# A change to a kernel

A Trainium2 kernel in Tile. Each change is traced through the code before it is run; then its result is given, and at the end why.

## The inputs

From the reference program:

~~~python
D_MODEL = 1024
BATCH = 1
SEQ = 256
DEPTH = 1
D_MIX = D_MODEL
D_CONV = D_MIX // 2
CONV_GROUPS = 8
CONV_GROUP_DIM = D_CONV // CONV_GROUPS
CONV_WIDTH = 3
GDN_HEADS = 4
GDN_HEAD_DIM = (D_MIX - D_CONV) // GDN_HEADS
GDN_WIDTH = GDN_HEADS * GDN_HEAD_DIM
GDN_CONV_WIDTH = 4
GDN_CHUNK = 64
D_FF = 2816
NORM_EPS = 1e-6
D_IN_PROJ = 3 * D_CONV + 4 * GDN_WIDTH + 2 * GDN_HEADS
CONV_DIM = 1024
CONV_KERNEL = 31
N_HEADS = 8
QK_NOPE_DIM = 128
QK_ROPE_DIM = 64
V_HEAD_DIM = 128
Q_LORA_RANK = 384
KV_LORA_RANK = 256
ROPE_THETA = 10000.0
Q_BLOCK = 128
D_FF_2 = 4 * D_MODEL
N_BRANCHES = 2
EPS = 1e-6
IN_WIDTHS = (2 * CONV_DIM, Q_LORA_RANK, KV_LORA_RANK, QK_ROPE_DIM, N_BRANCHES * D_MODEL)
IN_DIM = sum(IN_WIDTHS)
IN_SPLIT = tuple(int(v) for v in np.cumsum(IN_WIDTHS)[:-1])
_drawn_inputs = setup_inputs
def setup_inputs(seed=0):
    out = dict(first_inputs(seed))
    for name, value in second_inputs(seed + 1).items():
        if name != "x":
            out[name + "_2"] = value
    return out
def setup_inputs(seed=0):
    import zlib
    import numpy as np
    out = dict(_drawn_inputs(seed))
    spreads = {}
    factors = {'gdn_A_log': 3.783,
     'gdn_dt_bias': 8.0,
     'gdn_out_norm': 3.848,
     'ffn2_norm': 3.378,
     'b_ada_2': 3.886,
     'g_pre_mix_2': 7.503,
     'g_post_mix_2': 8.0,
     'g_pre_mlp_2': 8.0,
     'g_post_mlp_2': 8.0,
     'conv_b_2': 52.902,
     'conv_norm_g_2': 7.974,
     'conv_norm_b_2': 64.0,
     'q_norm_g_2': 8.0,
     'kv_norm_g_2': 8.0}
    for name, (base, spread) in spreads.items():
        noise = np.random.default_rng([zlib.crc32(name.encode()), seed]).standard_normal(out[name].shape)
        drawn = base * np.exp(spread * noise) if base else spread * noise
        out[name] = __import__('jax').numpy.asarray(drawn.astype(out[name].dtype))
    for name, factor in factors.items():
        out[name] = (out[name] * factor).astype(out[name].dtype)
    return out
~~~

## The kernel

This version passes the check below. Parts that the changes do not touch are left out, as marked.

~~~python
from contextlib import ExitStack
import numpy as np
import concourse.bass as bass
import concourse.tile as tile
from concourse import mybir
from concourse._compat import with_exitstack
F32 = mybir.dt.float32
F32R = mybir.dt.float32r
I32 = mybir.dt.int32
AF = mybir.ActivationFunctionType
ALU = mybir.AluOpType
AX = mybir.AxisListType
D = 1024
EPS = 1e-6
# ... lines 15 to 20 left out
COFF = {}
# ... lines 22 to 36 left out
def make_const():
# ... lines 38 to 44 left out
    v = {
        "ident": r == s, "ind2": r // 64 == np.arange(2)[None, :], "ones": np.ones((128, 1)),
        "maskb": np.concatenate([np.zeros((128, 128)), np.where(r >= s, 0.0, -1e30)], 1),
        "eps": np.full((128, 1), EPS), "invf": np.tile(np.append(invf, 0.0), (128, 1)),
# ... lines 49 to 61 left out
def layout(inputs):
# ... lines 63 to 83 left out
    lat = w[:, 2048:2752].reshape(8, 128, 704).transpose(1, 0, 2)
# ... lines 85 to 101 left out
def block_kernel(ctx: ExitStack, tc: tile.TileContext, W: dict, out: bass.AP, dbg=None):
    nc = tc.nc
    V, S, P, G = nc.vector, nc.scalar, nc.tensor, nc.gpsimd
# ... lines 105 to 110 left out
    natp = pool("nat", 2)
# ... lines 112 to 121 left out
    def C(n):
        o, w = KOFF[n]
        return con[:, o:o + w]
    def col(n, i=0, w=1):
        o, _ = COFF[n]
        return cols[:, o + i:o + i + w]
    ident = C("ident")
    TS = [slice(0, 128), slice(128, 256)]
    HS = [slice(0, 512), slice(512, 1024)]
    def ps():
        return psp.tile([128, 512], F32, name="ps")
    def ph(t=128):
        return ps().rearrange("p (h t) -> p h t", t=t)
    def small(n):
        return sm.tile([128, 8], F32, name="sm")[:, :n]
    lo_eng = [V]
# ... lines 138 to 141 left out
    def weights(name, u):
# ... lines 143 to 146 left out
        S.copy(hi[:, :n], raw[:, :n])
        lo_eng.append(lo_eng.pop(0))
        lo_eng[-1].tensor_tensor(out=lo[:, :n], in0=raw[:, :n], in1=hi[:, :n].bitcast(F32), op=ALU.subtract)
        return hi, lo
    def mm3(o, whi, wlo, x, first=True, last=True, nat=False):
        xh, xl = x
        for i, (a, b) in enumerate(((whi, xh), (whi, xl), (wlo, xh))):
            l, r = (b, a) if nat else (a, b)
# ... lines 155 to 160 stand in the diff
        for b in range(nb // 256):
            p = ph(256)
            for n in range(2):
# ... lines 164 to 196 stand in the diff
    def acc4():
        return [[ps() for _ in range(2)] for _ in range(2)]
    def bcast_row(name):
        n = W[name].shape[1]
        r = rowp.tile([128, D], F32, name="row")
        nc.sync.dma_start(r[:, :n], W[name].to_broadcast([128, n]))
        return r
    def xt_tiles():
        return [xtp.tile([128, 8, 256], F32R, name="x" + n) for n in "hl"]
    def xt_list(x, n=8, k0=0):
        return [(x[0][:, k0 + k, :], x[1][:, k0 + k, :]) for k in range(n)]
    def transpose_split(xn, x, t, n=4, k0=0):
        p = ph()
        for k in range(n):
            P.transpose(p[:, k, :], xn[:, k * 128:(k + 1) * 128], ident)
        split(x[0][:, k0:k0 + n, TS[t]], x[1][:, k0:k0 + n, TS[t]], p[:, :n, :])
    def rstd_of(ss, n, mul):
        r = small(n)
        S.activation(r, ss, AF.Sqrt, scale=mul, bias=C("eps"))
        V.reciprocal(out=r, in_=r)
        return r
    def want_sqrt():
        S.activation(small(1), C("eps"), AF.Sqrt)
    def sumsq(src, junk):
        ss = small(1)
        S.activation(junk, src, AF.Square, accum_out=ss)
        return ss
    def norm_to(x, t, src, r, row, shift=None):
        xn = natp.tile([128, D], F32, name="nat")
        for n in range(2):
            s = HS[n]
# ... lines 228 to 234 stand in the diff
                                   op0=ALU.mult, op1=ALU.add)
    def rms(t):
        j = natp.tile([128, D], F32, name="nat")
        return rstd_of(sumsq(xs[t], j), 1, 1.0 / D)
    xs = []
    for t in range(2):
        a = cst.tile([128, D], F32, name=f"x{t}")
        nc.sync.dma_start(a, W["x"][t])
        xs.append(a)
    nc.scalar.dma_start(con, W["const"])
    row0 = bcast_row("ffn1_norm")
# ... lines 246 to 248 left out
    def ada_gen(pl, u0, u1):
# ... lines 250 to 252 left out
        for u in range(u0, u1):
            raw = load("ada", u, 2048)
            for i in range(2):
                j = pl.tile([128, D], F32, name="adaj")
                V.tensor_tensor_reduce(out=j, in0=raw[:, i * D:i * D + D], in1=crow, op0=ALU.mult, op1=ALU.add,
                                       scale=1.0, scalar=0.0, accum_out=mod[:, 2 * u + i:2 * u + i + 1])
# ... lines 259 to 261 left out
        V.tensor_tensor(out=mod, in0=mod, in1=col("b_ada_2", 0, 48), op=ALU.add)
# ... lines 263 to 266 left out
        for i, (g, o) in enumerate((("g_post_mix_2", 16), ("g_post_mlp_2", 40))):
            V.tensor_tensor(out=modc[:, 16 + i * 8:24 + i * 8], in0=mod[:, o:o + 8], in1=col(g, 0, 8), op=ALU.mult)
        for i, o in enumerate((0, 24)):
            V.tensor_copy(modc[:, 32 + i * 8:40 + i * 8], mod[:, o:o + 8])
        p = ps()
        P.transpose(p[:48, :128], modc, ident)
# ... lines 273 to 275 left out
        yield
    def mod_row(i):
# ... lines 278 to 296 stand in the diff
                    in_pair(j, t)
                    gh, gl = tiles()
                    split(gh, gl, t)
# ... lines 300 to 314 stand in the diff
                p = ps()
# ... lines 316 to 356 stand in the diff
    def hcol(a):
        return a.unsqueeze(2).to_broadcast([128, 4, 128])
    def mm4(lhs, rhs, tr=False, n=128):
        p = ph(n)
        for h in range(4):
            if tr:
                P.transpose(p[:, h, :], lhs(h), ident)
# ... lines 364 to 370 stand in the diff
        def mh(t=128):
            return m2.tile([128, 512], F32, name="m2").rearrange("p (h t) -> p h t", t=t)
# ... lines 373 to 383 left out
        zs = [mh() for _ in range(2)]
        ba = nar("ba", 8)
        def use_z(t, i, p):
            S.activation(zs[t][:, i * 2:i * 2 + 2, :], p[:, :256].rearrange("p (h d) -> p h d", d=128), AF.Silu)
# ... lines 388 to 394 stand in the diff
        Dn, DT = [mh(), mh()], [mh(), mh()]
        def decays():
            S.activation(beta, ba[:, :, 0:4], AF.Exp, scale=-1.0)
            V.tensor_scalar(out=beta, in0=beta, scalar1=1.0, scalar2=None, op0=ALU.add)
            V.reciprocal(out=beta, in_=beta)
            V.tensor_tensor(out=sp, in0=ba[:, :, 4:8], in1=sml[:, 4:8].unsqueeze(1).to_broadcast([128, 2, 4]), op=ALU.add)
            V.tensor_scalar(out=t0, in0=sp, scalar1=-1.0, scalar2=None, op0=ALU.mult)
            V.tensor_tensor(out=t0, in0=t0, in1=sp, op=ALU.max)
            S.activation(t0, t0, AF.Exp, scale=-1.0)
            V.tensor_scalar(out=t1, in0=t0, scalar1=1.0, scalar2=None, op0=ALU.add)
# ... lines 405 to 421 left out
            for c in range(2):
                p = mm4(lambda h: gc[:, c, h:h + 1].to_broadcast([128, 128]), lambda h: ident)
                for h in range(4):
                    g1 = gc[:, c, h:h + 1]
# ... lines 426 to 444 left out
        def padded():
            pd = padp.tile([128, 260], F32, name="pad")
            G.memset(pd[:, 0:3], 0.0)
            return pd
        qkv = {n: mxp.tile([128, 4, 256], F32, name="T" + n) for n in "kqv"}
        qT, kT, vT = qkv["q"], qkv["k"], qkv["v"]
        def qkv_fill(n):
            u0, w0 = {"k": (8, 4), "q": (6, 0), "v": (10, 8)}[n]
            for u in range(2):
                def use(b, p):
                    for i in range(2):
                        pd = padded()
                        S.copy(pd[:, 3:259], p[:, i, :])
# ... lines 458 to 484 stand in the diff
            yield
            for c in range(2):
                p = mm4(lambda h: kT[:, h, cs[c]], lambda h: kT[:, h, cs[c]])
                V.tensor_tensor(out=Dn[c], in0=p, in1=Dn[c], op=ALU.mult)
            yield
            for c in range(2):
                L = Dn[c]
                p = mm4(lambda h: L[:, h, :], None, True)
                x = mh()
                S.copy(x, p)
                Xm.append(x)
# ... lines 496 to 506 left out
            for l in range(1, 7):
                b = 1 << l
                ms = []
                for c in range(2):
# ... lines 511 to 515 left out
                    ms.append(m1)
                yield
                for c in range(2):
# ... lines 519 to 521 left out
                    for a, d, e in ((Tm[c], p, 0), (Ym[c], q, 1)):
                        V.tensor_tensor(out=half4(a, l, e), in0=half4(a, l, e), in1=d.rearrange("p h (n b) -> p h n b", b=b),
                                        op=ALU.subtract)
# ... lines 525 to 531 stand in the diff
                V.tensor_tensor(out=b, in0=p, in1=hcol(beta[:, c, :]), op=ALU.mult)
                bv.append(b)
            yield
            for c in range(2):
                p = mm4(lambda h: kT[:, h, cs[c]], lambda h: qT[:, h, cs[c]])
                V.tensor_tensor(out=DT[c], in0=p, in1=DT[c], op=ALU.mult)
            p = mm4(lambda h: kT[:, h, cs[0]], None, True)
            kd = mh()
# ... lines 540 to 565 left out
            def norm(c):
                o = os_[c]
                sq = mh()
# ... lines 569 to 591 left out
        rc = nar("rc", 8)
        def conv_fill():
            for u in range(2):
                cc = mh(256)
                pds = []
                def use_cc(b, p):
                    S.copy(cc, p)
                def use_ch(b, p):
                    for i in range(2):
                        pd = padded()
                        V.tensor_tensor(out=pd[:, 3:259], in0=p[:, i, :], in1=cc[:, i, :], op=ALU.mult)
                        taps(pd, 3, "conv_short_w", u * 2 + i, yc[:, u * 2 + i, :])
                def use_cb(b, p):
                    y = yc[:, u * 2:u * 2 + 2, :]
# ... lines 606 to 621 stand in the diff
                G.tensor_copy(rx[:, c, :].rearrange("p (g e) -> p g e", e=64),
                              rc[:, c, u * 4:u * 4 + 4].unsqueeze(2).to_broadcast([128, 4, 64]))
            p = ph(256)
            for i in range(2):
                for c in range(2):
                    P.matmul(out=p[:, i, cs[c]], lhsT=rx[:, c, i * 128:i * 128 + 128], rhs=ident, start=True, stop=True)
            for i in range(2):
                k = u * 2 + i
# ... lines 630 to 665 stand in the diff
        X, fn, gs, sh = X3
        residual(t, acc, 0.5)
        j = natp.tile([128, D], F32, name="nat")
        s1 = sumsq(xs[t], j)
        V.tensor_tensor(out=xs[t], in0=xs[t], in1=fn, op=ALU.mult)
        s2 = sumsq(xs[t], j)
        r1 = rstd_of(s1, 1, 1.0 / D)
        f = small(1)
        V.tensor_tensor(out=f, in0=r1, in1=r1, op=ALU.mult)
# ... lines 675 to 685 stand in the diff
        def mh(t=256):
            return m2.tile([128, 512], F32, name="n2").rearrange("p (h t) -> p h t", t=t)
# ... lines 688 to 691 left out
        ang, rn = [mh()[:, 0, 0:64].rearrange("p (t d) -> p t d", d=32) for _ in range(2)]
        def rotary():
            V.tensor_copy(pos, posi)
            for t in range(2):
                V.tensor_scalar(out=ang[:, t, :], in0=C("invf")[:, 0:32], scalar1=pos[:, t:t + 1], scalar2=None, op0=ALU.mult)
# ... lines 697 to 707 left out
            V.tensor_scalar(out=rn, in0=rn, scalar1=-1.0, scalar2=float(np.pi / 2), op0=ALU.mult, op1=ALU.add)
            S.activation(cos, rn, AF.Sin)
        def rope(o, src, t, h):
            def tb(a):
                return a[:, t, :].unsqueeze(1).unsqueeze(1).to_broadcast([128, h, 2, 32])
            a = m2.tile([128, 512], F32, name="n2")[:, :h * 64].rearrange("p (h e d) -> p h e d", e=2, d=32)
# ... lines 714 to 721 stand in the diff
        Lt = xt_tiles()
        LL = xt_list(Lt, 5)
        krT = mxp.tile([128, 2, 256], F32, name="krT")
        rotary()
        lw = [(weights("lat", 0), 3), (weights("lat", 1), 3), (weights("lat2", 0), 2)]
        lat = []
        for t in range(2):
            a, b = ps(), ps()
            lat.append((a, b))
            k = 0
            for (hi, lo), kk in lw:
                for i in range(kk):
                    for p, o, w in ((a, 0, 384), (b, 384, 320)):
# ... lines 735 to 751 stand in the diff
            S.copy(krT[:, :, t * 128:t * 128 + 128], p[:, 0:256].rearrange("p (e t) -> p e t", t=128))
        uc = mxp.tile([128, 8, 256], F32, name="uc")
        pads = {}
        def glu_fill(j):
            sg = mh()
            def use_b(b, p):
                S.activation(sg, p, AF.Sigmoid)
            def use_a(b, p):
                for i in range(2):
                    pd = padp.tile([128, 286], F32, name="pad2")
# ... lines 762 to 769 stand in the diff
                    yield
                acc = ps()[:, :256]
                for k in range(31):
                    src = pads[c][:, k:k + 256]
                    w = col("conv_w_2", c * 31 + k)
                    if k == 0:
                        V.tensor_scalar(out=acc, in0=src, scalar1=w, scalar2=col("conv_b_2", c), op0=ALU.mult, op1=ALU.add)
                    else:
                        V.scalar_tensor_tensor(out=uc[:, c, :] if k == 30 else acc, in0=src, scalar=w, in1=acc,
                                               op0=ALU.mult, op1=ALU.add)
                    if k % n == n - 1:
                        yield
            yield
        O = []
        scale = 1.0 / float(np.sqrt(192.0))
        qT, kT = [mxp.tile([128, 4, 256], F32, name=n) for n in ("qT", "kT")]
        vn = mxp.tile([128, 2, 512], F32, name="vn")
# ... lines 787 to 792 stand in the diff
                    s = slice(k * 256, k * 256 + 256)
# ... lines 794 to 805 stand in the diff
                for n in range(2):
                    for k in range(2):
# ... lines 808 to 831 stand in the diff
                                               op1=ALU.max, scale=1.0, scalar=-3e38, accum_out=mx[:, e:e + 1])
                    V.tensor_scalar(out=mx, in0=mx, scalar1=-scale, scalar2=None, op0=ALU.mult)
                    for e in range(2):
                        S.activation(s[:, e, :], s[:, e, :], AF.Exp, bias=mx[:, e:e + 1], scale=scale, accum_out=sm_[:, e:e + 1])
# ... lines 836 to 849 stand in the diff
                    h = hp * 2 + e
                    hs = slice(h * 128, h * 128 + 128)
                    P.matmul(out=p[:, e, 0:128], lhsT=vn[:, 0, hs], rhs=pa[:, e, 0:128], start=True, stop=True)
                    P.matmul(out=p[:, e, 128:256], lhsT=vn[:, 0, hs], rhs=pa[:, e, 128:256], start=True, stop=False)
                    P.matmul(out=p[:, e, 128:256], lhsT=vn[:, 1, hs], rhs=pb[:, e, :], start=False, stop=True)
                k = g * 4 + hp * 2
                split(O[0][:, k:k + 2, :], O[1][:, k:k + 2, :], p)
                yield
        ga, gb = [mxp.tile([128, 8, 256], F32, name=n) for n in ("ga", "gb")]
# ... lines 859 to 866 stand in the diff
            for c in range(8):
                s = uc[:, c, :]
                if sq:
                    s = mh()[:, 0, :]
                    S.activation(s, uc[:, c, :], AF.Square)
                P.matmul(out=st, lhsT=ones_r, rhs=s, start=c == 0, stop=c == 7)
            return st
        Yx = []
        def ln_work():
# ... lines 876 to 884 left out
            S.activation(rs, p, AF.Sqrt, scale=1.0 / D, bias=C("eps"))
            V.reciprocal(out=rs, in_=rs)
            yield
            Yx.extend(xt_tiles())
            for c in range(0, 8, 2):
                u2 = uc[:, c:c + 2, :]
                V.tensor_tensor(out=u2, in0=u2, in1=rs.unsqueeze(1).to_broadcast([128, 2, 256]), op=ALU.mult)
                for i in (c, c + 1):
# ... lines 893 to 920 stand in the diff
            s = slice(u * 2, u * 2 + 2)
            def use_y(b, p):
# ... lines 923 to 933 stand in the diff
        V.tensor_tensor(out=s0, in0=s0, in1=s1, op=ALU.add)
        r = rstd_of(s0, 1, 1.0 / D)
        y = natp.tile([128, D], F32, name="nat")
        for n in range(2):
            s = HS[n]
            V.scalar_tensor_tensor(out=y[:, s], in0=acc[n], scalar=r, in1=gp[:, s], op0=ALU.mult, op1=ALU.mult)
            V.tensor_tensor(out=xs[t][:, s], in0=y[:, s], in1=xs[t][:, s], op=ALU.add)
# ... lines 941 to 967 stand in the diff
        def use(t, i, p):
# ... lines 969 to 977 stand in the diff
           for n, a in arrays.items()}
# ... lines 979 to 981 left out
def kernel(**inputs):
    import concourse.bacc as bacc
    from concourse.bass_utils import run_bass_kernel_spmd
# ... lines 985 to 989 left out
~~~

## The check

Each version is built for the chip and then run in the instruction-level simulator with its race detector on. The run must end, and the outputs must be finite and agree with the reference within bounds. A version can fail by a data race, a semaphore race, a deadlock, NaN or inf, wrong values, a read of memory that it has not written, or a refusal by the build. The simulator fills memory that was never written with NaN and refuses most reads of bytes that still belong to an earlier tile. Tile gives a tile its slot at its first write; tiles of one tag take their slots in the order in which the code first writes them, while other ready work may be reordered; a deadlock over slots is found when the kernel is built.

## Change 1, to the kernel above

~~~diff
--- before.py
+++ after.py
@@ -155,6 +155,22 @@
             P.matmul(out=o, lhsT=l, rhs=r, start=first and i == 0, stop=last and i == 2)
     def tok(x, t):
         return x[0][:, TS[t]], x[1][:, TS[t]]
+    deferred, workers = [], []
+    def later(n, fn):
+        deferred.append([n, fn])
+    def flush():
+        while deferred:
+            deferred.pop(0)[1]()
+    def tick():
+        for d in deferred:
+            d[0] -= 1
+        while deferred and deferred[0][0] <= 0:
+            deferred.pop(0)[1]()
+        for g in workers:
+            next(g, None)
+    def drain(g):
+        for _ in g:
+            pass
     def t_unit(name, u, X, nb=256, consume=None):
         hi, lo = weights(name, u)
         nk = len(X)
@@ -164,33 +180,34 @@
                 for k in range(nk):
                     s = slice(k * nb + b * 256 + n * 128, k * nb + b * 256 + n * 128 + 128)
                     mm3(p[:, n, :], hi[:, s], lo[:, s], X[k], k == 0, k == nk - 1)
-                if n == 0:
-                    yield
-            consume(b, p)
-            yield
+                    if k == 3 and nk == 8:
+                        tick()
+                if n == 1:
+                    consume(b, p)
+                tick()
     def n_half(acc, w, X, t, first, last):
         for n in range(2):
             for k in range(len(X)):
                 s = slice(k * 1024 + n * 512, k * 1024 + n * 512 + 512)
                 mm3(acc[n], w[0][:, s], w[1][:, s], tok(X[k], t), first and k == 0, last and k == len(X) - 1, nat=True)
+            tick()
     def n_acc(acc, name, u, X, first, last):
         w = weights(name, u)
         for t in range(2):
             n_half(acc[t], w, X, t, first, last)
-            yield
-    def n_tail(acc, items, finish, first=False):
+    def n_tail(acc, items, fin, first=False):
         ws = [weights(name, u) for name, u, _ in items]
-        for t in range(2):
-            for i, (_, _, X) in enumerate(items):
-                n_half(acc[t], ws[i], X, t, first and i == 0, i == len(items) - 1)
-            finish(t)
-    def drain(g):
-        for _ in g:
-            pass
-    def weave(fill, work, n=1):
-        for _ in fill:
-            for _ in range(n):
-                next(work, None)
+        for i, (_, _, X) in enumerate(items):
+            n_half(acc[0], ws[i], X, 0, first and i == 0, i == len(items) - 1)
+        g = fin(0, acc[0])
+        next(g)
+        for i, (_, _, X) in enumerate(items):
+            if i == len(items) - 1:
+                drain(g)
+            n_half(acc[1], ws[i], X, 1, first and i == 0, i == len(items) - 1)
+        g = fin(1, acc[1])
+        next(g)
+        return g
     def split(hi, lo, src):
         S.copy(hi, src)
         V.tensor_tensor(out=lo, in0=src, in1=hi.bitcast(F32), op=ALU.subtract)
@@ -228,7 +245,9 @@
             V.scalar_tensor_tensor(out=xn[:, s], in0=src[:, s], scalar=r, in1=row[:, s], op0=ALU.mult, op1=ALU.mult)
             if shift is not None:
                 V.tensor_tensor(out=xn[:, s], in0=xn[:, s], in1=shift[:, s], op=ALU.add)
-            transpose_split(xn[:, s], x, t, 4, n * 4)
+        yield
+        for n in range(2):
+            transpose_split(xn[:, HS[n]], x, t, 4, n * 4)
     def residual(t, acc, scale):
         for n in range(2):
             V.scalar_tensor_tensor(out=xs[t][:, HS[n]], in0=acc[n], scalar=scale, in1=xs[t][:, HS[n]],
@@ -278,19 +297,18 @@
         r = rowp.tile([128, D], F32, name="row")
         nc.sync.dma_start(r, modr[i:i + 1, :].to_broadcast([128, D]))
         return r
-    def ffn_like(n_out, pairs, in_pair, lead, finish, ada=None, hold=3, nlead=1):
+    def ffn_like(n_out, pairs, in_pair, lead, fin, ada=None, hold=3, nlead=1):
         with ExitStack() as es:
             fa = es.enter_context(tc.tile_pool(name="fa", bufs=3))
             fg = es.enter_context(tc.tile_pool(name="fg", bufs=8))
-            acc = None
-            todo = []
             def tiles():
                 return [fg.tile([128, 2, 256], F32R, name="fg") for _ in range(2)]
+            gs = [tiles() for _ in range(nlead)]
+            lead(gs, fa)
+            acc = acc4()
+            todo = []
             for j in range(pairs):
                 if j < nlead:
-                    if j == 0:
-                        gs = [tiles() for _ in range(nlead)]
-                        lead(gs, fa)
                     gh, gl = gs[j]
                 else:
                     t = fa.tile([128, 2, 256], F32, name="fa")
@@ -300,15 +318,15 @@
                 if ada is not None:
                     for _ in range(2 if j % 3 == 1 else 1):
                         next(ada, None)
-                if acc is None:
-                    acc = acc4()
                 todo.append((n_out, j, [(gh[:, n, :], gl[:, n, :]) for n in range(2)]))
-                if j >= nlead and len(todo) > (hold if j == pairs - 1 else 1):
-                    while len(todo) > (hold if j == pairs - 1 else 1):
-                        nm, u, X2 = todo.pop(0)
-                        drain(n_acc(acc, nm, u, X2, u == 0, False))
-            n_tail(acc, todo, lambda t: finish(t, acc[t]))
-    def lead_units(names, XL, n, consume):
+                while j >= nlead and len(todo) > 1 and todo[0][1] < pairs - hold:
+                    flush()
+                    nm, u, X2 = todo.pop(0)
+                    n_acc(acc, nm, u, X2, u == 0, False)
+            if ada is not None:
+                drain(ada)
+            return n_tail(acc, todo, fin)
+    def lead_units(names, XL, n, consume, g1):
         ws = [weights(*u) for u in names]
         for t in range(2):
             for i, (hi, lo) in enumerate(ws):
@@ -316,41 +334,48 @@
                 for k in range(8):
                     s = slice(k * n, k * n + n)
                     mm3(p[:, :n], hi[:, s], lo[:, s], tok(XL[k], t), k == 0, k == 7, nat=True)
+                    if k == 3:
+                        tick()
                 consume(t, i, p)
-    def ffn(name, XL, finish, u0, u1):
+                tick()
+            if t == 0:
+                drain(g1)
+    def ffn(name, XL, fin, g1, u0, u1):
         with ExitStack() as es:
             ada = ada_gen(es.enter_context(tc.tile_pool(name="ada", bufs=1)), u0, u1)
-            ffn_body(name, XL, finish, ada)
-    def ffn_body(name, XL, finish, ada):
-        def in_pair(j, t):
-            drain(t_unit(name + "_in", j, XL, consume=lambda b, p: S.activation(t, p, AF.Silu)))
-            drain(t_unit(name + "_in", 11 + j, XL,
-                         consume=lambda b, p: V.tensor_tensor(out=t, in0=p, in1=t, op=ALU.mult)))
-            if j == 10:
-                want_sqrt()
-        def lead(gs, fa):
-            tmp = {}
-            def use(t, i, p):
-                if i % 2 == 0:
-                    a = tmp[t] = fa.tile([128, 2, 256], F32, name="fa").rearrange("p a b -> p (a b)")
-                    S.activation(a[:, :256], p[:, :256], AF.Silu)
-                else:
-                    a = tmp[t]
-                    V.tensor_tensor(out=a[:, :256], in0=p[:, :256], in1=a[:, :256], op=ALU.mult)
-                    transpose_split(a, gs[i // 2], t, 2)
-            lead_units([(name + "_in", i // 2 + 11 * (i % 2)) for i in range(2 * len(gs))], XL, 256, use)
-        ffn_like(name + "_out", 11, in_pair, lead, finish, ada)
+            def in_pair(j, t):
+                t_unit(name + "_in", j, XL, consume=lambda b, p: S.activation(t, p, AF.Silu))
+                t_unit(name + "_in", 11 + j, XL,
+                       consume=lambda b, p: V.tensor_tensor(out=t, in0=p, in1=t, op=ALU.mult))
+                if j == 10:
+                    want_sqrt()
+            def lead(gs, fa):
+                tmp = {}
+                def use(t, i, p):
+                    if i % 2 == 0:
+                        a = tmp[t] = fa.tile([128, 2, 256], F32, name="fa").rearrange("p a b -> p (a b)")
+                        S.activation(a[:, :256], p[:, :256], AF.Silu)
+                    else:
+                        a = tmp[t]
+                        V.tensor_tensor(out=a[:, :256], in0=p[:, :256], in1=a[:, :256], op=ALU.mult)
+                        later(2, lambda: transpose_split(a, gs[i // 2], t, 2))
+                lead_units([(name + "_in", i // 2 + 11 * (i % 2)) for i in range(2 * len(gs))], XL, 256, use, g1)
+            return ffn_like(name + "_out", 11, in_pair, lead, fin, ada)
+    def to_ffn(scale, norm):
+        st = []
+        def fin(t, acc):
+            if t == 0:
+                st.extend([xt_tiles(), bcast_row(norm)])
+            residual(t, acc, scale)
+            yield from norm_to(st[0], t, xs[t], rms(t), st[1])
+        return st, fin
     X = xt_tiles()
     want_sqrt()
-    for t in range(2):
-        norm_to(X, t, xs[t], rms(t), row0)
-    X1 = []
-    def finish1(t, acc):
-        if t == 0:
-            X1.extend([xt_tiles(), bcast_row("mix_norm")])
-        residual(t, acc, 0.5)
-        norm_to(X1[0], t, xs[t], rms(t), X1[1])
-    ffn("ffn1", xt_list(X), finish1, 0, 12)
+    drain(norm_to(X, 0, xs[0], rms(0), row0))
+    g1 = norm_to(X, 1, xs[1], rms(1), row0)
+    next(g1)
+    X1, fin = to_ffn(0.5, "mix_norm")
+    g1 = ffn("ffn1", xt_list(X), fin, g1, 0, 12)
     dump("h1", xs[0])
     def bh(ap):
         return ap.unsqueeze(1).to_broadcast([128, 4, 128])
@@ -364,7 +389,7 @@
             else:
                 P.matmul(out=p[:, h, :], lhsT=lhs(h), rhs=rhs(h), start=True, stop=True)
         return p
-    def mixer1(es, XL, finish):
+    def mixer1(es, XL, fin, g1):
         mxp = es.enter_context(tc.tile_pool(name="mx", bufs=1))
         m2 = es.enter_context(tc.tile_pool(name="m2", bufs=10))
         padp = es.enter_context(tc.tile_pool(name="pad", bufs=2))
@@ -388,7 +413,7 @@
             V.tensor_copy(ba[:, t, i * 4:i * 4 + 4], p[:, 256:260])
             if i:
                 G.tensor_tensor(out=zs[t], in0=zs[t], in1=bh(rowg), op=ALU.mult)
-        lead_units([("mix_z", 0), ("mix_z", 1)], XL, 260, use_z)
+        lead_units([("mix_z", 0), ("mix_z", 1)], XL, 260, use_z, g1)
         beta, sp, t0, t1, t2, u1 = [nar(n) for n in ("beta", "sp", "t0", "t1", "t2", "u1")]
         gc, egc, nbe = nar("gc"), nar("egc"), nar("nbe")
         kdec = mxp.tile([128, 4], F32, name="kdec")
@@ -458,27 +483,30 @@
                         dst = qkv[n][:, u * 2 + i, :]
                         taps(pd, 4, "gdn_conv_w", w0 + u * 2 + i, dst)
                         S.activation(dst, dst, AF.Silu)
-                yield from t_unit("mix_t", u0 + u, XL, consume=use)
+                t_unit("mix_t", u0 + u, XL, consume=use)
         cs = TS
         rk, rq = nar("rk"), nar("rq")
         def l2(T, r):
+            sqs = [mh(256), mh(256)]
+            for i in range(2):
+                S.activation(sqs[i], T[:, i * 2:i * 2 + 2, :], AF.Square)
+            yield
             stat = ps()
-            for h in range(0, 4, 2):
-                sq = mh(256)
-                S.activation(sq, T[:, h:h + 2, :], AF.Square)
-                for e in range(2):
-                    for c in range(2):
-                        o = c * 4 + h + e
-                        P.matmul(out=stat[:, o:o + 1], lhsT=sq[:, e, cs[c]], rhs=C("ones"), start=True, stop=True)
+            for h in range(4):
+                for c in range(2):
+                    P.matmul(out=stat[:, c * 4 + h:c * 4 + h + 1], lhsT=sqs[h // 2][:, h % 2, cs[c]], rhs=C("ones"),
+                             start=True, stop=True)
             rv = r.rearrange("p c h -> p (c h)")
             S.activation(rv, stat[:, :8], AF.Sqrt, bias=C("eps"))
             V.reciprocal(out=rv, in_=rv)
+            yield
         Tm = [mxp.tile([128, 4, 128], F32, name=f"T{c}") for c in range(2)]
         Ym = [mxp.tile([128, 4, 128], F32, name=f"Y{c}") for c in range(2)]
         Xm, bv = [], []
         def inverse():
-            l2(kT, rk)
-            yield
+            while "k" not in have:
+                yield
+            yield from l2(kT, rk)
             for c in range(2):
                 p = mm4(lambda h: rk[:, c, h:h + 1].to_broadcast([128, 128]), lambda h: ident)
                 V.tensor_tensor(out=kT[:, :, cs[c]], in0=p, in1=kT[:, :, cs[c]], op=ALU.mult)
@@ -525,7 +553,9 @@
                 yield
         def gdn(Y):
             vn = [vT[:, :, cs[c]] for c in range(2)]
-            l2(qT, rq)
+            while "v" not in have:
+                yield
+            yield from l2(qT, rq)
             for c in range(2):
                 p = mm4(lambda h: vT[:, h, cs[c]], None, True)
                 b = mh()
@@ -606,16 +636,20 @@
                     V.tensor_tensor(out=y, in0=p, in1=y, op=ALU.mult)
                     sq = mh(256)
                     S.activation(sq, y, AF.Square)
-                    st = ps().rearrange("p (c g) -> p c g", g=4)[:, 0:2, :]
-                    for i in range(2):
-                        for c in range(2):
-                            P.matmul(out=st[:, c, i * 2:i * 2 + 2], lhsT=sq[:, i, cs[c]], rhs=C("ind2"), start=True, stop=True)
-                    r = rc[:, :, u * 4:u * 4 + 4]
-                    S.activation(r, st, AF.Sqrt, scale=1.0 / 64, bias=C("eps"))
-                    V.reciprocal(out=r, in_=r)
-                yield from t_unit("mix_t", 2 + u, XL, consume=use_cc)
-                yield from t_unit("mix_t", 4 + u, XL, consume=use_ch)
-                yield from t_unit("mix_t", u, XL, consume=use_cb)
+                    def stats(u=u):
+                        st = ps().rearrange("p (c g) -> p c g", g=4)[:, 0:2, :]
+                        for i in range(2):
+                            for c in range(2):
+                                P.matmul(out=st[:, c, i * 2:i * 2 + 2], lhsT=sq[:, i, cs[c]], rhs=C("ind2"),
+                                         start=True, stop=True)
+                        r = rc[:, :, u * 4:u * 4 + 4]
+                        S.activation(r, st, AF.Sqrt, scale=1.0 / 64, bias=C("eps"))
+                        V.reciprocal(out=r, in_=r)
+                    later(2, stats)
+                    later(4, lambda u=u: conv_out(Y, u))
+                t_unit("mix_t", 2 + u, XL, consume=use_cc)
+                t_unit("mix_t", 4 + u, XL, consume=use_ch)
+                t_unit("mix_t", u, XL, consume=use_cb)
         def conv_out(Y, u):
             rx = mh(256)
             for c in range(2):
@@ -630,36 +664,36 @@
                 V.scalar_tensor_tensor(out=yc[:, k, :], in0=p[:, i, :], scalar=col("conv_out_norm", k), in1=yc[:, k, :],
                                        op0=ALU.mult, op1=ALU.mult)
             split(Y[0][:, u * 2:u * 2 + 2, :], Y[1][:, u * 2:u * 2 + 2, :], yc[:, u * 2:u * 2 + 2, :])
-        weave(qkv_fill("k"), decays())
-        inv = inverse()
-        weave(qkv_fill("q"), inv)
-        weave(qkv_fill("v"), inv)
+        have = set()
+        Yt = []
+        def run_all():
+            yield from decays()
+            yield from inverse()
+            yield from gdn(Yt)
+        work = run_all()
+        workers.append(work)
+        for n in "kqv":
+            qkv_fill(n)
+            have.add(n)
         Y = xt_tiles()
+        Yt.extend(Y)
         YL = xt_list(Y)
-        work = (x for g in (inv, gdn(Y)) for x in g)
-        weave(conv_fill(), work)
-        for u in range(2):
-            conv_out(Y, u)
+        conv_fill()
+        flush()
         acc = acc4()
-        weave(n_acc(acc, "mix_out", 0, YL[0:2], True, False), work, 2)
-        weave(n_acc(acc, "mix_out", 1, YL[2:4], False, False), work, 2)
+        n_acc(acc, "mix_out", 0, YL[0:2], True, False)
         drain(work)
+        workers.remove(work)
         want_sqrt()
-        n_tail(acc, [("mix_out", 2, YL[4:6]), ("mix_out", 3, YL[6:8])], lambda t: finish(t, acc[t]))
-    def to_ffn(scale, norm):
-        st = []
-        def finish(t, acc):
-            if t == 0:
-                st.extend([xt_tiles(), bcast_row(norm)])
-            residual(t, acc, scale)
-            norm_to(st[0], t, xs[t], rms(t), st[1])
-        return st, finish
+        return n_tail(acc, [("mix_out", u, YL[u * 2:u * 2 + 2]) for u in range(1, 4)], fin)
     with ExitStack() as es:
         X2, fin = to_ffn(1.0, "ffn2_norm")
-        mixer1(es, xt_list(X1[0]), fin)
+        lo_eng[:] = [G]
+        g1 = mixer1(es, xt_list(X1[0]), fin, g1)
+        lo_eng[:] = [V]
     dump("h2", xs[1])
     X3 = []
-    def finish3(t, acc):
+    def fin3(t, acc):
         if t == 0:
             X3.append(xt_tiles())
             X3.extend([bcast_row("final_norm"), mod_row(0), mod_row(4)])
@@ -675,11 +709,11 @@
         V.tensor_tensor(out=f, in0=f, in1=s2, op=ALU.mult)
         r2 = rstd_of(f, 1, 1.0 / D)
         V.tensor_tensor(out=r2, in0=r2, in1=r1, op=ALU.mult)
-        norm_to(X, t, xs[t], r2, gs, sh)
+        yield from norm_to(X, t, xs[t], r2, gs, sh)
         V.tensor_scalar(out=xs[t], in0=xs[t], scalar1=r1, scalar2=None, op0=ALU.mult)
-    ffn("ffn2", xt_list(X2[0]), finish3, 12, 24)
+    g1 = ffn("ffn2", xt_list(X2[0]), fin3, g1, 12, 24)
     dump("h3", xs[0])
-    def mixer2(es, XL, finish):
+    def mixer2(es, XL, fin, g1):
         mxp = es.enter_context(tc.tile_pool(name="my", bufs=1))
         m2 = es.enter_context(tc.tile_pool(name="n2", bufs=4))
         padp = es.enter_context(tc.tile_pool(name="pad2", bufs=3))
@@ -714,8 +748,8 @@
             b = m2.tile([128, 512], F32, name="n2")[:, :h * 64].rearrange("p (h e d) -> p h e d", e=2, d=32)
             V.tensor_tensor(out=a, in0=src, in1=tb(cos), op=ALU.mult)
             V.tensor_tensor(out=b, in0=src, in1=tb(sin), op=ALU.mult)
-            G.tensor_tensor(out=o[:, :, 0, :], in0=a[:, :, 0, :], in1=b[:, :, 1, :], op=ALU.subtract)
-            G.tensor_tensor(out=o[:, :, 1, :], in0=a[:, :, 1, :], in1=b[:, :, 0, :], op=ALU.add)
+            V.tensor_tensor(out=o[:, :, 0, :], in0=a[:, :, 0, :], in1=b[:, :, 1, :], op=ALU.subtract)
+            V.tensor_tensor(out=o[:, :, 1, :], in0=a[:, :, 1, :], in1=b[:, :, 0, :], op=ALU.add)
         rows = rowp.tile([128, D], F32, name="row")
         nc.sync.dma_start(rows[:, 0:384], W["q_norm_g_2"].to_broadcast([128, 384]))
         nc.sync.dma_start(rows[:, 384:640], W["kv_norm_g_2"].to_broadcast([128, 256]))
@@ -735,17 +769,25 @@
                         s = slice(i * 704 + o, i * 704 + o + w)
                         mm3(p[:, :w], hi[:, s], lo[:, s], tok(XL[k], t), k == 0, k == 7, nat=True)
                     k += 1
+                    tick()
+            if t == 0:
+                drain(g1)
         def lat_norm(t):
-            for p, o, n, k0 in ((lat[t][0], 0, 384, 0), (lat[t][1], 384, 256, 3)):
+            xns = []
+            for p, o, n in ((lat[t][0], 0, 384), (lat[t][1], 384, 256)):
                 xn = natp.tile([128, D], F32, name="nat")
                 r = rstd_of(sumsq(p[:, :n], xn[:, :n]), 1, 1.0 / n)
                 V.scalar_tensor_tensor(out=xn[:, :n], in0=p[:, :n], scalar=r, in1=rows[:, o:o + n], op0=ALU.mult, op1=ALU.mult)
-                transpose_split(xn, Lt, t, n // 128, k0)
+                xns.append(xn)
             kr = m2.tile([128, 512], F32, name="n2")
             G.memset(kr[:, 64:192], 0.0)
             rope(kr[:, 0:64].rearrange("p (h e d) -> p h e d", h=1, e=2),
                  lat[t][1][:, 256:320].rearrange("p (h e d) -> p h e d", h=1, e=2), t, 1)
-            G.tensor_copy(kr[:, 192:256], kr[:, 0:64])
+            V.tensor_copy(kr[:, 192:256], kr[:, 0:64])
+            for _ in range(4):
+                yield
+            transpose_split(xns[0], Lt, t, 3, 0)
+            transpose_split(xns[1], Lt, t, 2, 3)
             p = ps()
             for e in range(2):
                 P.transpose(p[:, e * 128:e * 128 + 128], kr[:, e * 128:e * 128 + 128], ident)
@@ -762,8 +804,8 @@
                     G.memset(pd[:, 0:30], 0.0)
                     V.tensor_tensor(out=pd[:, 30:286], in0=p[:, i, :], in1=sg[:, i, :], op=ALU.mult)
                     pads[j * 2 + i] = pd
-            yield from t_unit("glu", 4 + j, XL, consume=use_b)
-            yield from t_unit("glu", j, XL, consume=use_a)
+            t_unit("glu", 4 + j, XL, consume=use_b)
+            t_unit("glu", j, XL, consume=use_a)
         def conv_work(n):
             for c in range(8):
                 while c not in pads:
@@ -787,6 +829,11 @@
         qrT = mxp.tile([128, 2, 256], F32, name="qrT")
         def qk_fill(g):
             w = weights("uq_r", g)
+            def qrt(t, qr):
+                p = ph()[:, 0:2, :]
+                for k in range(2):
+                    P.transpose(p[:, k, :], qr[:, k * 128:k * 128 + 128], ident)
+                S.copy(qrT[:, :, TS[t]], p)
             for t in range(2):
                 p = ps()[:, :256]
                 for k in range(3):
@@ -794,12 +841,9 @@
                     mm3(p, w[0][:, s], w[1][:, s], tok(LL[k], t), k == 0, k == 2, nat=True)
                 qr = m2.tile([128, 512], F32, name="n2")[:, :256]
                 rope(qr.rearrange("p (h e d) -> p h e d", e=2, d=32), p.rearrange("p (h e d) -> p h e d", e=2, d=32), t, 4)
-                yield
-                p = ph()[:, 0:2, :]
-                for k in range(2):
-                    P.transpose(p[:, k, :], qr[:, k * 128:k * 128 + 128], ident)
-                S.copy(qrT[:, :, TS[t]], p)
-            yield from t_unit("uq_n", g, LL[0:3], 512, lambda b, p: S.copy(qT[:, b * 2:b * 2 + 2, :], p))
+                later(4, lambda t=t, qr=qr: qrt(t, qr))
+            tick()
+            t_unit("uq_n", g, LL[0:3], 512, lambda b, p: S.copy(qT[:, b * 2:b * 2 + 2, :], p))
             w = weights("ukv", g)
             for b in range(2):
                 p = ph(256)
@@ -808,24 +852,26 @@
                         s = slice(k * 1024 + b * 256 + n * 128, k * 1024 + b * 256 + n * 128 + 128)
                         mm3(p[:, n, :], w[0][:, s], w[1][:, s], LL[3 + k], k == 0, k == 1)
                 S.copy(kT[:, b * 2:b * 2 + 2, :], p)
-            yield
+                tick()
             for t in range(2):
                 p = ps()
                 for k in range(2):
                     s = slice(k * 1024 + 512, k * 1024 + 1024)
                     mm3(p, w[0][:, s], w[1][:, s], tok(LL[3 + k], t), k == 0, k == 1, nat=True)
                 S.copy(vn[:, t, :], p)
-            yield
-        def attn_fill(g):
-            for hp in range(2):
-                pT = []
+                tick()
+            flush()
+        def attn(g):
+            def scores(hp):
+                buf = natp.tile([128, D], F32, name="nat")
+                res = []
                 for t in range(2):
                     nk = 128 * (t + 1)
                     p = ph(256)[:, :, :nk]
                     for e in range(2):
                         P.matmul(out=p[:, e, :], lhsT=qT[:, hp * 2 + e, TS[t]], rhs=kT[:, hp * 2 + e, :nk], start=True, stop=False)
                         P.matmul(out=p[:, e, :], lhsT=qrT[:, hp, TS[t]], rhs=krT[:, e, :nk], start=False, stop=True)
-                    s = mh()[:, :, :nk]
+                    s = buf[:, t * 256:t * 256 + 2 * nk].rearrange("p (e k) -> p e k", e=2)
                     mx, sm_ = small(2), small(2)
                     for e in range(2):
                         V.tensor_tensor_reduce(out=s[:, e, :], in0=p[:, e, :], in1=C("maskb")[:, 256 - nk:], op0=ALU.add,
@@ -836,14 +882,24 @@
                     V.reciprocal(out=sm_, in_=sm_)
                     for e in range(2):
                         V.tensor_scalar(out=s[:, e, :], in0=s[:, e, :], scalar1=sm_[:, e:e + 1], scalar2=None, op0=ALU.mult)
-                    pT.append(s)
+                    res.append(s)
+                return res, buf[:, 768:1024].rearrange("p (e q) -> p e q", e=2)
+            nxt = scores(0)
+            for hp in range(2):
+                pT, pb = nxt
+                yield
+                yield
+                yield
+                if hp == 0:
+                    nxt = scores(1)
                     yield
-                pa, pb = mh(), mh(128)[:, 0:2, :]
+                pa = mh()
                 for dst, s, k in ((pa[:, :, TS[0]], pT[0], 0), (pa[:, :, TS[1]], pT[1], 0), (pb, pT[1], 1)):
                     p = ph()[:, 0:2, :]
                     for e in range(2):
                         P.transpose(p[:, e, :], s[:, e, TS[k]], ident)
                     S.copy(dst, p)
+                yield
                 yield
                 p = ph(256)
                 for e in range(2):
@@ -859,8 +915,8 @@
         def gate_fill(i):
             g = (ga, gb)[i]
             for u in range(4):
-                yield from t_unit("gates", i * 4 + u, XL,
-                                  consume=lambda b, p: S.activation(g[:, u * 2:u * 2 + 2, :], p, AF.Sigmoid))
+                t_unit("gates", i * 4 + u, XL,
+                       consume=lambda b, p: S.activation(g[:, u * 2:u * 2 + 2, :], p, AF.Sigmoid))
         ones_r = C("ones").to_broadcast([128, 128])
         def chan_mean(sq):
             st = ps()[:, :256]
@@ -893,28 +949,44 @@
                     S.activation(uc[:, i, :], uc[:, i, :], AF.Silu, scale=col("conv_norm_g_2", i), bias=col("conv_norm_b_2", i))
                 split(Yx[0][:, c:c + 2, :], Yx[1][:, c:c + 2, :], u2)
             yield
-        def chain(*gens):
-            for g in gens:
-                yield from g
-        conv = conv_work(4)
-        lo_eng[:] = [G, V]
-        drain(glu_fill(0))
-        lat_norm(0)
-        lat_norm(1)
-        weave(chain(glu_fill(1), qk_fill(0), glu_fill(2)), conv, 1)
-        O.extend(xt_tiles())
-        OL = xt_list(O)
         def out_fill():
             for u in range(4):
                 def use_o(b, p):
                     V.tensor_tensor(out=gb[:, u * 2:u * 2 + 2, :], in0=p, in1=gb[:, u * 2:u * 2 + 2, :], op=ALU.mult)
-                yield from t_unit("attn_out", u, OL, consume=use_o)
-        weave(chain(attn_fill(0), glu_fill(3), qk_fill(1), attn_fill(1), gate_fill(1), out_fill()), conv, 1)
+                t_unit("attn_out", u, OL, consume=use_o)
+        conv = conv_work(3)
+        lats = [lat_norm(0), lat_norm(1)]
+        for g in lats:
+            workers.append(g)
+        glu_fill(0)
+        for g in lats:
+            drain(g)
+            workers.remove(g)
+        workers.append(conv)
+        glu_fill(1)
+        qk_fill(0)
+        O.extend(xt_tiles())
+        OL = xt_list(O)
+        at = attn(0)
+        workers.append(at)
+        glu_fill(2)
+        glu_fill(3)
+        drain(at)
+        workers.remove(at)
+        qk_fill(1)
+        at = attn(1)
+        workers.append(at)
+        gate_fill(1)
+        drain(at)
+        workers.remove(at)
+        out_fill()
         drain(conv)
-        lo_eng[:] = [V]
+        workers.remove(conv)
         ln = ln_work()
-        weave(gate_fill(0), ln)
+        workers.append(ln)
+        gate_fill(0)
         drain(ln)
+        workers.remove(ln)
         Z = xt_tiles()
         ZL = xt_list(Z)
         for u in range(4):
@@ -923,11 +995,11 @@
                 V.tensor_tensor(out=ga[:, s, :], in0=p, in1=ga[:, s, :], op=ALU.mult)
                 V.tensor_tensor(out=ga[:, s, :], in0=gb[:, s, :], in1=ga[:, s, :], op=ALU.add)
                 split(Z[0][:, s, :], Z[1][:, s, :], ga[:, s, :])
-            drain(t_unit("conv_out", u, xt_list(Yx), consume=use_y))
+            t_unit("conv_out", u, xt_list(Yx), consume=use_y)
         want_sqrt()
         acc = acc4()
-        drain(n_acc(acc, "w_out", 0, ZL[0:2], True, False))
-        n_tail(acc, [("w_out", u, ZL[u * 2:u * 2 + 2]) for u in range(1, 4)], lambda t: finish(t, acc[t]))
+        n_acc(acc, "w_out", 0, ZL[0:2], True, False)
+        return n_tail(acc, [("w_out", u, ZL[u * 2:u * 2 + 2]) for u in range(1, 4)], fin)
     def post(t, acc, gp, dst=None):
         j = natp.tile([128, D], F32, name="nat")
         s0, s1 = sumsq(acc[0], j[:, HS[0]]), sumsq(acc[1], j[:, HS[1]])
@@ -941,27 +1013,30 @@
             if dst is not None:
                 nc.sync.dma_start(dst[TS[t], s], xs[t][:, s])
     X4 = []
-    def finish4(t, acc):
+    def fin4(t, acc):
         if t == 0:
             X4.append(xt_tiles())
             X4.extend([mod_row(2), mod_row(1), mod_row(5)])
         X, gp, gs, sh = X4
         post(t, acc, gp)
-        norm_to(X, t, xs[t], rms(t), gs, sh)
+        yield from norm_to(X, t, xs[t], rms(t), gs, sh)
     with ExitStack() as es:
-        mixer2(es, xt_list(X3[0]), finish4)
+        lo_eng[:] = [G]
+        g1 = mixer2(es, xt_list(X3[0]), fin4, g1)
+        lo_eng[:] = [V]
     dump("x3", xs[0])
     gp2 = []
-    def finish5(t, acc):
+    def fin5(t, acc):
         if t == 0:
             gp2.append(mod_row(3))
         post(t, acc, gp2[0], out)
+        yield
     XL = xt_list(X4[0])
     def mlp_in(j, t):
         def use(b, p):
             S.activation(t, p, AF.Relu)
             S.activation(t, t, AF.Square)
-        drain(t_unit("mlp_in", j, XL, consume=use))
+        t_unit("mlp_in", j, XL, consume=use)
         if j == 15:
             want_sqrt()
     def mlp_lead(gs, fa):
@@ -969,9 +1044,9 @@
             a = fa.tile([128, 2, 256], F32, name="fa").rearrange("p a b -> p (a b)")
             S.activation(a[:, :256], p[:, :256], AF.Relu)
             S.activation(a[:, :256], a[:, :256], AF.Square)
-            transpose_split(a, gs[i], t, 2)
-        lead_units([("mlp_in", i) for i in range(len(gs))], XL, 256, use)
-    ffn_like("mlp_out", 16, mlp_in, mlp_lead, finish5, nlead=2)
+            later(2, lambda: transpose_split(a, gs[i], t, 2))
+        lead_units([("mlp_in", i) for i in range(len(gs))], XL, 256, use, g1)
+    ffn_like("mlp_out", 16, mlp_in, mlp_lead, fin5, nlead=2)
 _SHAPE = (1, 256, 1024)
 def build(nc, arrays, dbg=None):
     aps = {n: nc.dram_tensor(f"in_{n}", a.shape, mybir.dt.from_np(a.dtype), kind="ExternalInput").ap()
~~~

### Trace

1. Hunks in diff order:
 - `deferred`, `workers`, `tick`, `flush` are new. `t_unit`, `n_half` and `n_acc` become plain functions that tick.
 - `n_tail` takes a generator and returns the one for t=1.
 - `norm_to` yields before its transposes (tags `nat`, `ps`, xt).
 - `ffn_like` and `lead_units` take `g1`, and lead transposes are deferred (tag `fa`).
 - mixer1: `l2` holds two `m2` tiles over a yield; `stats` and `conv_out` are deferred; there is one worker; `lo_eng` is G.
 - mixer2: rope moves to V; `lat_norm` and attention become workers; scores sit in `nat`; `qrt` is deferred; conv takes 3 taps per tick.
 - `fin3`, `fin4` and `fin5` become generators.

2. Helpers. Does a deferred function see a changed loop variable? `later(2, lambda: transpose_split(a, gs[i // 2], t, 2))` binds locals of one call of `use`. `stats(u=u)` closes over `sq` of one `use_cb` call, and `qrt` binds `t=t, qr=qr`. No worker or deferred body calls `tick`, so no generator re-enters itself. Closed.

3. A tick at `k == 3` inserts other matmuls into an open accumulation group. Each `ps` tile is [128,512] fp32, 2048 bytes, one bank. The Trainium skill's PSUM page says `first_mm` clears bits over the bank and quadrants written. The inserted work writes other live tiles, hence other banks. Within `p`, the n=0 group ends before n=1 starts, and cleared bits leave its data in place. Closed.

4. `norm_to` and `g1`. Is X read for t=1 before it is written? `lead_units` runs t=0 with `tok(XL[k], 0)`, then `drain(g1)`, then t=1; the lat loop drains likewise. `t_unit`, which reads both halves, follows. The t=0 half is drained in `n_tail` before the last item. The xn of t=1 holds one of two `nat` slots, and no `nat` allocation lies between `next(g)` and the drain. Row and shift are read before the yield. In `fin3` the scaling of `xs[1]` by `r1` comes at the mixer2 drain, ahead of `fin4`. Closed.

5. `ffn_like`, 11 pairs. j=0: the lead registers t=0 with count 2; the tick after consume gives 1, and the k==3 tick of t=1 runs it. The t=1 transposes run at the first tick of j=1, and `flush()` precedes `n_acc`. j=5: one entry is popped. At j=9 and j=10 entries 8, 9, 10 remain, 6 `fg` tiles of 8. For mlp with two leads, each `fa` tile is transposed one unit later, under 3 slots. `drain(ada)` precedes `fin`, so `mod_row` follows the generator's end. The returned generator uses nat, xt, sm and xs, none from closed pools. Three tail weights were already held by the earlier mixer2 tail.

6. mixer1 order. `inverse` waits for "k" in `have`; `gdn` waits for "v", and `Yt.extend(Y)` follows that add with no tick between. `sqs` are both written before the matmuls. After `use_cb` for u=0 the tick leaves 1 and 3; the next unit's k==3 runs `stats`, and its n=1 k==3 tick runs `conv_out`. For u=1 `flush()` does both. Head rows YL[4:8] are read only after `drain(work)`. Data order closes.

7. m2 slots, 10. zs 2, Dn 2, DT 2 and sqs 2 make 8 at the k normalisation. In `gdn`, `cc` or `sq` adds one. Could `sq` hold a slot that a gdn tile needs, while the `ps` of `stats` is ordered behind a matmul on that tile? That needs a gdn peak of 10. Lines 540 to 565 and 569 to 591 are left out, so the peak cannot be counted. Level work with `cc` already overlapped in the old weave. This remains a residual risk, not a finding.

8. `lat_norm` on two `nat` slots. The first tick of `glu_fill(0)` runs both generators: `lat_norm(0)` fills two slots and keeps them for four yields, and `lat_norm(1)` wants two more. Is it a cycle? Its first `Square` waits for the release of `xns[0]`, which needs the transposes of the fifth step. Those need `ps` tiles, preceded in code only by glu tiles, and these depend on neither the blocked tile nor its smalls. The scheduler may move this ready work ahead. Banks: lat holds up to 4, glu 1 or 2. In n2, kr0, kr1 and two rope tiles make 4 and the rope pair frees. No cycle.

9. Convolution pads, 3 slots. Channel c starts at tick 10c+1, with 10 yields each. `glu_fill(1)` writes pads 2 and 3 after tick 7; pad 3 waits for c=0, whose accumulator exists since tick 1. In `glu_fill(2)`, pad 5 waits for c=2, started at tick 21. In `glu_fill(3)`, after tick 32, pad 6 waits for c=3 and pad 7 for c=4, whose `ps` is first written at tick 41, inside `qk_fill(1)`. Does an earlier `ps` depend on pad 7? `sg` holds one of four n2 slots meanwhile. Then qr0, a1, b1 fill the other three and qr1 waits for qr0. `qrt(0)` needs only qr0, and its `ps` comes before that of `qrt(1)`. It frees, c=4 runs on V, and pad 7 gets its slot.

10. Attention. `buf`: t=0 uses columns 0:256, t=1 256:768, `pb` 768:1024; no overlap and all read parts are written. `scores(1)` takes the second `nat` slot before hp 0 releases the first, total 2. `pa` gets both halves from pT[0] and pT[1]. `flush()` ends `qk_fill`, so `qrT` is whole before `attn`; `drain(at)` precedes the overwrite by `qk_fill(1)`.

11. Engines. The G subtract reads and writes SBUF `raw`, `hi`, `lo`; the PSUM page forbids only PSUM there. Rope on V has SBUF tiles a and b starting in the same quadrant. `uc` is drained before `ln_work`, and `gb` is filled by `gate_fill(1)` before `out_fill`.

12. Forecast: no printed line breaks order, data or space. The riskiest new access is `lat_norm(1)` writing `nat` while `lat_norm(0)` holds both slots; the transposes of step 8, independent of it, release them. What remains is the uncounted m2 peak in gdn, a possible deadlock.

Verdict before the run: it passes the check (chance of passing: 77 in 100).

### Result

The version passed the check.

## Why change 1 passed

A near version read memory that it had not written, or went out of bounds:

~~~text
RuntimeError: Attempt to read data for sbuf tensor yc_2086 (id: 240) accessed memory that's potentially conflicting with
  - fg_1501 (line 305, id: 159)
  - fg_1653 (line 305, id: 173)
~~~

From that version to this one:

~~~diff
--- before.py
+++ after.py
@@ -637,5 +637,5 @@
                     sq = mh(256)
                     S.activation(sq, y, AF.Square)
-                    def stats():
+                    def stats(u=u):
                         st = ps().rearrange("p (c g) -> p c g", g=4)[:, 0:2, :]
                         for i in range(2):
@@ -647,5 +647,5 @@
                         V.reciprocal(out=r, in_=r)
                     later(2, stats)
-                    later(4, lambda: conv_out(Y, u))
+                    later(4, lambda u=u: conv_out(Y, u))
                 t_unit("mix_t", 2 + u, XL, consume=use_cc)
                 t_unit("mix_t", 4 + u, XL, consume=use_ch)
~~~

The likeliest break is the work deferred by `use_cb`, because `u` is the loop variable of `conv_fill`, not a local of `use_cb`. For `u` = 0 the callbacks register with counts 2 and 4. The unit's closing `tick()` leaves 1 and 3, and the loop then moves `u` to 1. The first tick of `t_unit("mix_t", 2 + u, ...)` runs `stats`. Two ticks later, at the n = 1, k == 3 tick, `conv_out` runs. Both therefore run after `u` has changed, and `def stats(u=u)` and `lambda u=u: conv_out(Y, u)` keep the 0.

The near version lacks exactly those two defaults. Its deferred call becomes `conv_out(Y, 1)` and reads `in1=yc[:, k, :]` for k = 2 and 3. At that point `use_ch` for `u` = 1, which fills those rows through `taps`, has not run. The message names a read of `yc_2086` over bytes of two earlier `fg` tiles, which fits. That this call is the reader is likely, since the message names no instruction. Late `stats` alone would have written entries 4 to 7 along the last axis of `rc` instead of 0 to 3 (not run).

The deciding rule is Python's late binding of closure variables, seen in the code; the refusal of stale bytes comes from the check and the message.

On a chip. No chip run of this version is shown, and a pass in the simulator leaves that open.

The trace in hindsight. Step 1 is false in one detail: `ffn_like` takes no `g1`; `lead_units`, `ffn` and the two mixers do. Steps 2 and 6 carry the case together. Step 2 asked about a changed loop variable and quoted `stats(u=u)`, but passed over the same default on `conv_out`. Step 6 recounts correctly: 1 and 3 left, then the next unit's first and third ticks. Step 12 ranked `lat_norm(1)` as the riskiest access, whereas the near version's run shows the `u` binding was a live risk.

The pass settles, for the build and simulator, the m2 peak that step 7 could not count, the two `nat` slots of step 8 and the pad chain of step 9. Step 7 rested on left-out lines, and step 2's claim that no worker calls `tick` also covers bodies partly left out.

To carry over. When immediate work in a loop is turned into callbacks run by later ticks, count the ticks to each callback and check that every enclosing loop variable it uses is bound at registration, each callback separately.
